# A change to a kernel

A Trainium2 kernel in raw Bass. Each change is traced through the code before it is run; then its result is given, and at the end why.

## The inputs

From the reference program:

~~~python
D_MODEL = 1024
BATCH = 1
SEQ = 1024
DEPTH = 1
HEAD_DIM = 64
N_HEADS = D_MODEL // HEAD_DIM
D_MIX = N_HEADS * HEAD_DIM
H_FOX = 3 * N_HEADS // 8
H_GDN = 3 * N_HEADS // 8
H_GLA = N_HEADS - H_FOX - H_GDN
FOX_DIM = H_FOX * HEAD_DIM
GDN_DIM = H_GDN * HEAD_DIM
GLA_DK = HEAD_DIM // 2
GLA_DV = HEAD_DIM
GLA_K_DIM = H_GLA * GLA_DK
GLA_V_DIM = H_GLA * GLA_DV
GLA_RANK = 16
GLA_TAU = 16.0
CONV_K = 4
Q_BLOCK = 128
CHUNK = 64
N_GROUPS = 4
EXPERTS_PER_GROUP = 8
N_EXPERTS = N_GROUPS * EXPERTS_PER_GROUP
TOP_K = 2
D_EXPERT = D_MODEL // 2
MOE_BLOCK = 128
RMS_EPS = 1e-6
N_IN = 3 * FOX_DIM + H_FOX + 4 * GDN_DIM + 2 * H_GDN + 2 * GLA_K_DIM + 2 * GLA_V_DIM + GLA_RANK
F32 = jnp.float32
kernel_name = 'hybrid_fox_gdn_gla_hier_moe'
_drawn_inputs = setup_inputs
def setup_inputs(seed: int = 0) -> dict:
    key = jax.random.key(seed)
    ks = jax.random.split(key, 24)
    L = DEPTH
    def normal(k, shape, scale):
        return jax.random.normal(k, shape, F32) * scale
    def gain(k, shape):
        return 1.0 + 0.1 * jax.random.normal(k, shape, F32)
    dt = jnp.exp(jax.random.uniform(ks[9], (L, H_GDN), F32, math.log(1e-3), math.log(1e-1)))
    return {
        'x': normal(ks[0], (BATCH, SEQ, D_MODEL), 1.0),
        'attn_norm': gain(ks[1], (L, D_MODEL)),
        'w_in': normal(ks[2], (L, D_MODEL, N_IN), D_MODEL ** -0.5),
        'fox_q_norm': gain(ks[3], (L, HEAD_DIM)),
        'fox_k_norm': gain(ks[4], (L, HEAD_DIM)),
        'fox_f_bias': jax.random.uniform(ks[5], (L, H_FOX), F32, 1.0, 4.0),
        'fox_o_norm': gain(ks[6], (L, HEAD_DIM)),
        'gdn_conv': normal(ks[7], (L, CONV_K, 3 * GDN_DIM), CONV_K ** -0.5),
        'gdn_a_log': jnp.log(jax.random.uniform(ks[8], (L, H_GDN), F32, 1.0, 16.0)),
        'gdn_dt_bias': dt + jnp.log(-jnp.expm1(-dt)),
        'gdn_o_norm': gain(ks[10], (L, HEAD_DIM)),
        'gla_w_a2': normal(ks[11], (L, GLA_RANK, GLA_K_DIM), GLA_RANK ** -0.5),
        'gla_b_a': normal(ks[12], (L, GLA_K_DIM), 0.1),
        'gla_o_norm': gain(ks[13], (L, GLA_DV)),
        'w_out': normal(ks[14], (L, D_MIX, D_MODEL), D_MIX ** -0.5),
        'ffn_norm': gain(ks[15], (L, D_MODEL)),
        'w_router_group': normal(ks[16], (L, D_MODEL, N_GROUPS), D_MODEL ** -0.5),
        'b_router_group': normal(ks[17], (L, N_GROUPS), 0.01),
        'w_router_expert': normal(ks[18], (L, D_MODEL, N_EXPERTS), D_MODEL ** -0.5),
        'b_router_expert': normal(ks[19], (L, N_EXPERTS), 0.01),
        'w_expert_gate': normal(ks[20], (L, N_EXPERTS, D_MODEL, D_EXPERT), D_MODEL ** -0.5),
        'w_expert_up': normal(ks[21], (L, N_EXPERTS, D_MODEL, D_EXPERT), D_MODEL ** -0.5),
        'w_expert_down': normal(ks[22], (L, N_EXPERTS, D_EXPERT, D_MODEL), D_EXPERT ** -0.5),
    }
def setup_inputs(seed=0):
    import zlib
    import numpy as np
    out = dict(_drawn_inputs(seed))
    spreads = {}
    factors = {'gla_b_a': 2.997, 'b_router_group': 5.972, 'b_router_expert': 4.442}
    for name, (base, spread) in spreads.items():
        noise = np.random.default_rng([zlib.crc32(name.encode()), seed]).standard_normal(out[name].shape)
        drawn = base * np.exp(spread * noise) if base else spread * noise
        out[name] = jnp.asarray(drawn.astype(out[name].dtype))
    for name, factor in factors.items():
        out[name] = (out[name] * factor).astype(out[name].dtype)
    return out
~~~

## The kernel

This version passes the check below. Parts that the changes do not touch are left out, as marked.

~~~python
from contextlib import ExitStack
import concourse.bass as bass
from concourse import mybir
P = 128
S = 1024
D = 1024
KD = D // P
NT = S // P
HD = 64
H_FOX, H_GDN, H_GLA = 6, 6, 4
FOX, GDN = H_FOX * HD, H_GDN * HD
DK, GK, GV = 32, 128, 256
RANK = 16
NG, EPG, NE = 4, 8, 32
DE = 512
# ... lines 16 to 25 left out
AX = mybir.AxisListType
# ... lines 27 to 50 left out
        self.eng, self.sem, self.n = eng, sem, 0
    def done(self, ins):
        self.n += 1
        ins.then_inc(self.sem, 1)
        self.eng.wait_ge(self.sem, self.n)
def trunk_kernel(nc, x, w_in, w_out, w_router, w_a2, w_g, w_u, w_d, params, consts, masks, out, dump=None, upto=99):
# ... lines 57 to 59 left out
    def sb(name, shape, dt=F32, c=None):
        names[name] = names.get(name, -1) + 1
        name += f"_{names[name]}" if names[name] else ""
        return (c or ctx).enter_context(nc.sbuf_tensor(name, shape, dt))
    phase_sems = [None]
    def sem(name):
        handle = nc.alloc_semaphore(name)
        if phase_sems[0] is not None:
            phase_sems[0].append(handle)
        return handle
# ... lines 70 to 76 left out
    with ctx:
        PS = ctx.enter_context(nc.psum_tensor("PS", [P, 8, 512], F32))
# ... lines 79 to 81 left out
        eps = sb("eps", [P, 1])
        wring = [sb(f"wring{i}", [P, KD, 512]) for i in range(3)]
        hT = sb("hT", [P, KD, S])
        mix = sb("mix", [P, NT, D])
# ... lines 86 to 88 left out
        ident, U, L, ones = (kc[:, i, :] for i in (K_ID, K_U, K_L, K_ONE))
        identb, mask_q, mask_incl, mask_strict, before = (km[:, i, :] for i in range(5))
        def par(name):
            a, b = PC[name]
            return prm[:, a:b]
# ... lines 94 to 125 left out
        with ExitStack() as c, nc.Block() as block:
# ... lines 127 to 173 left out
            def _(pe):
                pe.wait_ge(const_loaded, 48)
                for n in range(NT):
                    pe.wait_ge(h_ready, n + 1)
                    for b in range(2):
                        if n >= 2:
                            pe.wait_ge(hT_ready, 2 * (n - 2) + b + 1)
                        for k in range(4):
                            kk = 4 * b + k
# ... lines 183 to 186 left out
        with ExitStack() as fc:
# ... lines 188 to 190 left out
            with ExitStack() as c, nc.Block() as block:
# ... lines 192 to 206 left out
                dstep, astep = sem("f_dve_step"), sem("f_act_step")
# ... lines 208 to 252 left out
                def _(act):
# ... lines 254 to 261 left out
                    def evac(u):
                        ch, n = UNITS[u]
                        dst = qT if ch == CH_Q else kT
# ... lines 265 to 284 left out
                def _(dve):
# ... lines 286 to 293 left out
                    dve.tensor_tensor(fx[:, :, :], fmin[:, :, :], fexp[:, :, :], ALU.subtract).then_inc(lf_ready, 1)
# ... lines 295 to 321 left out
            with ExitStack() as c, nc.Block() as block:
# ... lines 323 to 332 left out
                p_turned, pT_ready, pv_ready, o_ready = sem("p_turned"), sem("pT_ready"), sem("pv_ready"), sem("o_ready")
                osq_ready, oss_ready, orr_ready, on_ready = sem("osq"), sem("oss"), sem("orr"), sem("on")
                dstep, astep = sem("a_dve_step"), sem("a_act_step")
# ... lines 336 to 342 left out
                def _(pe):
# ... lines 344 to 369 left out
                    def pv(u):
                        n, h = ATT[u]
                        i = u % 2
                        if u >= 2:
                            pe.wait_ge(o_ready, u - 1)
# ... lines 375 to 389 left out
                def norm_act(act, st, n):
                    act.wait_ge(o_ready, H_FOX * (n + 1))
                    if n >= 1:
                        act.wait_ge(on_ready, n)
                    act.activation(sq[:, :], mix[:, n, 0:FOX], ACT.Square).then_inc(osq_ready, 1)
                    act.wait_ge(oss_ready, n + 1)
                    st.done(act.activation(rr[:, :], ss[:, :], ACT.Ln, bias=eps[:, :], scale=1.0 / HD))
                    act.activation(rr[:, :], rr[:, :], ACT.Exp, scale=-0.5).then_inc(orr_ready, 1)
                @block.scalar
                def _(act):
                    st = Steps(act, astep)
                    for u, (n, h) in enumerate(ATT):
# ... lines 402 to 404 left out
                        if u >= 2:
                            act.wait_ge(pv_ready, u - 1)
                            act.wait_ge(o_ready, u - 1)
# ... lines 408 to 414 left out
                def _(dve):
                    st = Steps(dve, dstep)
                    def norm(n):
# ... lines 418 to 423 left out
                        dve.tensor_tensor(o, o, par("fox_o").unsqueeze(1).to_broadcast([P, H_FOX, HD]), ALU.mult)\
                           .then_inc(on_ready, 1)
                    def finish(u):
# ... lines 427 to 438 left out
                        dve.tensor_scalar(mix[:, n, h * HD:(h + 1) * HD], PS[:, 6 + i, 0:HD], rden[:, i:i + 1], None,
                                          ALU.mult).then_inc(o_ready, 1)
                    for u, (n, h) in enumerate(ATT):
# ... lines 442 to 445 left out
                        st.done(dve.tensor_reduce(mx[:, i:i + 1], lg, AX.X, ALU.max))
                        dve.tensor_scalar(mx[:, i:i + 1], mx[:, i:i + 1], -float(HD) ** -0.5, None, ALU.mult).then_inc(mx_ready, 1)
                        if u >= 1:
                            finish(u - 1)
                        if h == H_FOX - 1 and n >= 1:
                            norm(n - 1)
                    finish(len(ATT) - 1)
                    norm(NT - 1)
# ... lines 454 to 460 stand in the diff
            bias_j = sb("bias_j", N6, c=gc)
            beta, s_w, s_kd, s_q = (sb(n_, N6, c=gc) for n_ in ("beta", "s_w", "s_kd", "s_q"))
            e_last = sb("e_last", [P, NT, H_GDN // 2], c=gc)
            with ExitStack() as c, nc.Block() as block:
                new_phase(c)
                raw = sb("raw", [P, 2, S + 3], c=c)
                conv = sb("conv", [P, 2, S], c=c)
                sqT = sb("sqT", [P, S], c=c)
                ab = sb("ab", [P, NT, 2 * H_GDN], c=c)
                lnr = sb("lnr", [P, NT, 2 * H_GDN], c=c)
                t1, t2, t3 = (sb(n_, [P, NT, 2 * H_GDN], c=c) for n_ in ("t1", "t2", "t3"))
                ealog = sb("ealog", [P, H_GDN], c=c)
# ... lines 473 to 475 left out
                dstep, astep, pads = sem("g_dve_step"), sem("g_act_step"), sem("pads")
# ... lines 477 to 516 left out
                def _(act):
                    st = Steps(act, astep)
                    def silu(g):
                        act.wait_ge(conv_ready, g + 1)
                        act.activation(qkvT[:, g, :], conv[:, g % 2, :], ACT.Silu).then_inc(silu_ready, 1)
                        if g < 6:
# ... lines 523 to 525 left out
                            act.activation(sqT[:, :], qkvT[:, g, :], ACT.Square).then_inc(sqT_ready, 1)
# ... lines 527 to 538 left out
                    for n in range(NT):
                        act.wait_ge(gate_proj, n + 1)
                        st.done(act.activation(sgate[:, n, :], PS[:, 4 + n % 2, 0:GDN], ACT.Silu))
                        act.activation(ab[:, n, :], PS[:, 4 + n % 2, GDN:W_GAB], ACT.Copy).then_inc(gate_ready, 1)
# ... lines 543 to 549 left out
                    act.activation(ealog[:, :], par("a_log"), ACT.Exp).then_inc(sc_act, 1)
# ... lines 551 to 557 left out
                def _(dve):
# ... lines 559 to 573 left out
                    a, b = ab[:, :, 0:H_GDN], ab[:, :, H_GDN:12]
                    dt = par("dt_bias").unsqueeze(1).to_broadcast([P, NT, H_GDN])
                    st.done(dve.tensor_tensor(t1[:, :, 0:H_GDN], a, dt, ALU.add))
                    dve.tensor_copy(t1[:, :, H_GDN:12], b).then_inc(sc_dve, 1)
                    dve.wait_ge(sc_dve, 1)
                    st.done(dve.tensor_scalar(t3[:, :, 0:H_GDN], t1[:, :, 0:H_GDN], 0.0, None, ALU.max))
                    st.done(dve.tensor_scalar(t3[:, :, H_GDN:12], t1[:, :, H_GDN:12], 0.0, None, ALU.min))
                    dve.wait_ge(sc_act, 1)
                    st.done(dve.tensor_tensor(t3[:, :, 0:H_GDN], t3[:, :, 0:H_GDN], t2[:, :, 0:H_GDN], ALU.add))
                    st.done(dve.tensor_tensor(t3[:, :, H_GDN:12], t3[:, :, H_GDN:12], t2[:, :, H_GDN:12], ALU.subtract))
                    st.done(dve.tensor_scalar(ealog[:, :], ealog[:, :], -1.0, None, ALU.mult))
                    dve.tensor_tensor(g_[:, :, :], t3[:, :, 0:H_GDN],
                                      ealog[:, :].unsqueeze(1).to_broadcast([P, NT, H_GDN]), ALU.mult).then_inc(sc_dve, 1)
                    lb = t3[:, :, H_GDN:12]
                    import math
                    st.done(dve.tensor_scalar(row_q[:, :, :], lnr[:, :, 0:6], -0.5, -0.5 * math.log(HD), ALU.mult, ALU.add))
                    st.done(dve.tensor_scalar(t2[:, :, 0:6], lnr[:, :, 6:12], -0.5, None, ALU.mult))
                    lnrk = t2[:, :, 0:6]
                    st.done(dve.tensor_tensor(row_a[:, :, :], lb, lnrk, ALU.add))
                    dve.wait_ge(sc_pe, 1)
                    d, dl = (PS[:, 7, 48 * j:48 * j + 48].rearrange("p (n h) -> p n h", n=NT) for j in range(2))
                    st.done(dve.tensor_copy(beta[:, :, :], lb))
                    st.done(dve.tensor_tensor(bias_j[:, :, :], lnrk, d, ALU.subtract))
# ... lines 597 to 644 stand in the diff
                                for a in range(3):
                                    h = 2 * a + s
                                    o = PS[:, b, a * P:(a + 1) * P]
                                    pe.matmul(o, g_[:, n, h:h + 1].to_broadcast([P, P]), U, start=True, stop=False)
                                    pe.matmul(o, row[:, n, h:h + 1].to_broadcast([P, P]), ident, start=False, stop=False)
                                    mm = pe.matmul(o, identb, mask, start=False, stop=True)
                                mm.then_inc(dbc, 1)
                        for j in range(2):
                            for s in range(2):
                                b = (6 + s) if j == 0 else s
                                if j == 1:
                                    pe.wait_ge(kv_ready, 2 * n + s + 1)
                                for a in range(3):
                                    hs = slice(64 * s, 64 * s + 64)
                                    rhs = qkvT[hs, 3 + a, t] if j == 0 else qkvT[hs, a, t]
                                    mm = pe.matmul(PS[:, b, a * P:(a + 1) * P], qkvT[hs, 3 + a, t], rhs, start=True, stop=True)
# ... lines 661 to 718 stand in the diff
                            if n >= 1:
# ... lines 720 to 829 stand in the diff
            slr = sb("slr", [P, NT, GV], c=lc)
            qlT, klT, bT = (sb(n_, [P, S], c=lc) for n_ in ("qlT", "klT", "bT"))
            with ExitStack() as c, nc.Block() as block:
                new_phase(c)
                wa2 = sb("wa2", [RANK, GK], c=c)
                la1T = sb("la1T", [RANK, S], c=c)
                lx, le, lm_ = (sb(n_, [P, NT, GK], c=c) for n_ in ("lx", "le", "lmin"))
                wa2_loaded, lproj, l_ready, nproj, n_ready = (sem(n_) for n_ in ("wa2_loaded", "lproj", "l_ready", "nproj", "n_ready"))
                la_mm, lx_ready, ls_act, ls_ready, b_mm, b_ready = (sem(n_) for n_ in ("la_mm", "lx_ready", "ls_act", "ls_ready", "b_mm", "b_ready"))
                dstep, astep = sem("l_dve_step"), sem("l_act_step")
# ... lines 840 to 844 left out
                def _(pe):
                    chunk_ready(pe, CH_L)
                    for j, (a, w) in enumerate(((2 * GK, RANK), (0, GK), (GK, GK))):
# ... lines 848 to 874 left out
                def _(act):
                    st = Steps(act, astep)
                    act.preload_act_table_set("silu_and_others")
                    for j, dst in enumerate((la1T, qlT, klT)):
                        for b in range(2):
                            act.wait_ge(lproj, 2 * j + b + 1)
                            w = RANK if j == 0 else P
                            act.activation(dst[:, 512 * b:512 * b + 512], PS[0:w, 2 * (j % 2) + b, :], ACT.Copy).then_inc(l_ready, 1)
# ... lines 883 to 890 left out
                    act.activation(le[:, :, :], le[:, :, :], ACT.Ln, bias=1.0).then_inc(ls_act, 1)
                    act.wait_ge(b_mm, 1)
                    for b in range(2):
                        act.activation(bT[:, 512 * b:512 * b + 512], PS[:, 6 + b, :], ACT.Copy, scale=1.0 / 16).then_inc(b_ready, 1)
                @block.vector
                def _(dve):
# ... lines 897 to 905 left out
                    dve.tensor_tensor(lx[:, :, :], lm_[:, :, :], le[:, :, :], ALU.subtract).then_inc(ls_ready, 1)
                    go = par("gla_o").unsqueeze(1).to_broadcast([P, NT * H_GLA, HD])
                    sg = slr[:, :, :].rearrange("p n (h d) -> p (n h) d", d=HD)
# ... lines 909 to 911 left out
            with ExitStack() as c, nc.Block() as block:
# ... lines 913 to 921 left out
                osq = sb("osq", [P, NT, GV], c=c)
                oss, orr = sb("loss", [P, NT * H_GLA], c=c), sb("lorr", [P, NT * H_GLA], c=c)
                diff_ready, e_ready, qk_ready, sc_mm, sc_done = (sem(n_) for n_ in ("diff_ready", "e_ready", "qk_ready", "sc_mm", "sc_done"))
                kd_turned, kdn_ready, o_mm, kv_mm, o_ready, S_ready = (sem(n_) for n_ in (
                    "lkd_turned", "kdn_ready", "lo_mm", "kv_mm", "lo_ready", "lS_ready"))
                sq_done, ss_done, rr_done = sem("lsq_done"), sem("lss_done"), sem("lrr_done")
                dstep = sem("m_dve_step")
                astep = sem("m_act_step")
                LV = 7
# ... lines 931 to 934 left out
                def _(pe):
                    for l in range(LV + 1):
                        for n in range(NT):
                            pe.wait_ge(qk_ready, min(l + 1, LV + 1))
# ... lines 939 to 943 left out
                            for h in range(H_GLA):
                                hs = slice(DK * h, DK * h + DK)
# ... lines 946 to 948 left out
                    for n in range(NT):
                        t = slice(n * P, (n + 1) * P)
                        pe.wait_ge(qk_ready, LV + 2)
                        if n == 0:
                            pe.wait_ge(sc_done, (LV + 1) * NT)
                        pe.wait_ge(o_ready, n) if n else None
                        if n:
                            pe.wait_ge(kdn_ready, n)
                            pe.wait_ge(S_ready, n + 1)
                        pe.transpose(PS[:, 0, 0:P], kdT[:, t], ident).then_inc(kd_turned, 1)
                        pe.wait_ge(S_ready, n + 1)
# ... lines 960 to 963 left out
                        mm.then_inc(o_mm, 1)
# ... lines 965 to 967 left out
                def _(act):
                    st = Steps(act, astep)
                    for l in range(LV + 2):
                        act.wait_ge(diff_ready, l + 1)
                        act.activation(el_[:, :], el_[:, :], ACT.Exp).then_inc(e_ready, 1)
                    for n in range(NT):
# ... lines 974 to 976 left out
                        act.activation(kdn[:, :], PS[:, 0, 0:P], ACT.Copy).then_inc(kdn_ready, 1)
                        act.wait_ge(o_mm, n + 1)
                        act.activation(mix[:, n, FOX + GDN:D], PS[:, 1 + n % 2, 0:GV], ACT.Copy, scale=float(DK) ** -0.5)\
                           .then_inc(o_ready, 1)
                    act.wait_ge(o_ready, NT)
                    act.activation(osq[:, :, :], mix[:, :, FOX + GDN:D], ACT.Square).then_inc(sq_done, 1)
                    act.wait_ge(ss_done, 1)
                    st.done(act.activation(orr[:, :], oss[:, :], ACT.Ln, bias=eps[:, :], scale=1.0 / HD))
                    act.activation(orr[:, :], orr[:, :], ACT.Exp, scale=-0.5).then_inc(rr_done, 1)
                @block.vector
                def _(dve):
# ... lines 988 to 991 left out
                    def scores(u):
# ... lines 993 to 995 left out
                        src = PS[:, 4 * (u % 2):4 * (u % 2) + 4, 0:P]
# ... lines 997 to 1043 left out
        with ExitStack() as c, nc.Block() as block:
# ... lines 1045 to 1058 left out
            astep = sem("o_act_step")
# ... lines 1060 to 1170 left out
        with ExitStack() as c, nc.Block() as block:
# ... lines 1172 to 1179 left out
            pre, rank, ov, cum, big = rt("pre", NT, NE), rt("rank", NT, NE), rt("ov", NE), rt("cum", 2, NE), rt("big", NT, NE)
# ... lines 1181 to 1187 left out
            dstep = sem("r_dve_step")
# ... lines 1189 to 1299 left out
        with ExitStack() as c, nc.Block() as block:
# ... lines 1301 to 1305 left out
            sg = sb("sg", [P, DE], c=c)
# ... lines 1307 to 1317 left out
            def _(sp):
                def load(j, e, i):
                    src = (w_g, w_u, w_d)[j]
                    src = src[e] if isinstance(e, int) else src[bass.ds(e, 1), :, :].rearrange("o a b -> (o a) b")
                    dst = (wg_s[:, :, :], wu_s[:, :, :], wd_s)[j]
# ... lines 1323 to 1492 left out
def dump_now(nc, dump, key, env):
    for name, dst in dump.items():
        k, t = name.split("_", 1)
        if k == key:
            s = nc.alloc_semaphore("dump_" + name)
            with nc.Block() as block:
                @block.sync
                def _(sp):
                    src = env[t]
                    src = src[tuple(slice(0, w) for w in dst.shape)]
# ... lines 1503 to 1562 left out
~~~

## The check

Each version is built for the chip and then run in the instruction-level simulator with its race detector on. The run must end, and the outputs must be finite and agree with the reference within bounds. A version can fail by a data race, a semaphore race, a deadlock, NaN or inf, wrong values, a read of memory that it has not written, or a refusal by the build. The simulator fills memory that was never written with NaN and refuses most reads of bytes that still belong to an earlier tile. The race detector takes semaphore waits and drains, with what follows from them, as order. Queue order serves between TensorE's matmuls and transposes, except in the row-tile case below; on another engine it does not order a compute instruction's write after an earlier compute instruction's read, whatever the distance. It also counts as data races, when nothing orders them, two engines on one PSUM bank and 32-partition quadrant, reads included; two matmuls from different row tiles of one tiling mode into one bank and quadrant; and two Pool instructions in which different Q7 cores both read or both write the same 16 partitions, the cores being counted from each operand's start partition. A wait on an engine's compute instruction covers its earlier compute instructions. Most reads of SBUF or PSUM bytes last written under another tensor's name are refused, padding included.

## Change 1, to the kernel above

~~~diff
--- before.py
+++ after.py
@@ -454,7 +454,7 @@
         dump_now(nc, dump, "G", locals())
         with ExitStack() as gc:
             qkvT = sb("qkvT", [P, 9, S], c=gc)
-            sgate = sb("sgate", [P, NT, GDN], c=gc)
+            sgate = mix[:, :, FOX:FOX + GDN]
             N6 = [P, NT, H_GDN]
             g_ = sb("g_log", N6, c=gc)
             row_a, row_q = sb("row_a", N6, c=gc), sb("row_q", N6, c=gc)
@@ -597,48 +597,57 @@
                     st.done(dve.tensor_tensor(s_w[:, :, :], row_a[:, :, :], d, ALU.add))
                     st.done(dve.tensor_tensor(s_kd[:, :, :], lnrk, dl, ALU.add))
                     dve.tensor_tensor(s_q[:, :, :], row_q[:, :, :], d, ALU.add).then_inc(sc_dve, 1)
-                    go = par("gdn_o").unsqueeze(1).to_broadcast([P, NT * H_GDN, HD])
-                    sg = sgate[:, :, :].rearrange("p n (h d) -> p (n h) d", d=HD)
-                    st.done(dve.tensor_tensor(sg, sg, go, ALU.mult))
+                    go = par("gdn_o").unsqueeze(1).to_broadcast([P, H_GDN, HD])
+                    for n in range(NT):
+                        sg = sgate[:, n, :].rearrange("p (h d) -> p h d", d=HD)
+                        st.done(dve.tensor_tensor(sg, sg, go, ALU.mult))
             dump_now(nc, dump, "H", locals())
             with ExitStack() as c, nc.Block() as block:
                 new_phase(c)
                 kn, vn = sb("kn", [P, GDN], c=c), sb("vn", [P, GDN], c=c)
-                rv, rw, kd = (sb(n_, [P, GDN], c=c) for n_ in ("rv", "rw", "kd"))
-                M6 = [P, 2, 3, P]
-                AT, IT, X, Y, M, T1 = (sb(n_, M6, c=c) for n_ in ("AT", "IT", "X", "Y", "M", "T1"))
+                rv, rw, kd = (sb(n_, [P, 2, GDN], c=c) for n_ in ("rv", "rw", "kd"))
+                AT, X, M = (sb(n_, [P, 2, 3, P], c=c) for n_ in ("AT", "X", "M"))
+                IT, Y = (sb(n_, [P, 2, 2, 3, P], c=c) for n_ in ("IT", "Y"))
+                T1 = sb("T1", [P, 2, 3, HD], c=c)
                 wTn = sb("wTn", [P, 3, P], c=c)
                 vnew = sb("vnew", [P, 2, 3, HD], c=c)
                 St = sb("St", [P, 3, HD], c=c)
-                otmp = sb("otmp", [P, GDN], c=c)
+                ob, osq = sb("ob", [P, GDN], c=c), sb("gosq", [P, GDN], c=c)
                 oss, orr = sb("oss", [P, H_GDN], c=c), sb("orr", [P, H_GDN], c=c)
-                kv_turned, kv_ready, sc_ready = sem("kv_turned"), sem("kv_ready"), sem("sc_ready")
-                dbc, gam_ready, kk, AT_ready = sem("dbc"), sem("gam_ready"), sem("kk"), sem("AT_ready")
-                M_ready, XY_ready, T1_mm, T1_ready, D_mm = sem("M_ready"), sem("XY_ready"), sem("T1_mm"), sem("T1_ready"), sem("D_mm")
-                M0_turned, w_mm, w_ready, v_mm, v_ready, o_mm, o_ready = (sem(n_) for n_ in (
-                    "M0_turned", "w_mm", "w_ready", "v_mm", "v_ready", "o_mm", "go_ready"))
-                S_ready, os_act, oss_rdy, orr_rdy, on_ready = (sem(n_) for n_ in ("S_ready", "os_act", "oss_rdy", "orr_rdy", "gon_ready"))
-                dstep, astep, pstep = sem("h_dve_step"), sem("h_act_step"), sem("h_pool_step")
+                kv_turned, kv_ready, sc_ready, dbc, gam_ready, kk, AT_ready = (sem(n_) for n_ in (
+                    "kv_turned", "kv_ready", "sc_ready", "dbc", "gam_ready", "kk", "AT_ready"))
+                M_ready, M0_turned, X_ready, Y_ready = (sem(n_) for n_ in ("M_ready", "M0_turned", "X_ready", "Y_ready"))
+                T1_mm, T1_ready, D_mm, YT_mm = (sem(n_) for n_ in ("T1_mm", "T1_ready", "D_mm", "YT_mm"))
+                w_mm, w_ready, v_mm, v_ready, o_mm, o_ready, S_ready = (sem(n_) for n_ in (
+                    "w_mm", "w_ready", "v_mm", "v_ready", "o_mm", "go_ready", "S_ready"))
+                os_act, oss_rdy, orr_rdy, on_ready = (sem(n_) for n_ in ("os_act", "oss_rdy", "orr_rdy", "gon_ready"))
+                dstep, astep = sem("h_dve_step"), sem("h_act_step")
                 LV = 7
+                B_X, B_W, B_V, B_O, B_OI = (0, 1), 2, (3, 4), (5, 6), 7
                 def slots(ap, s):
                     return ap.rearrange("p (a s) -> p s a", s=2)[:, s, :]
                 def hcols(ap, s):
                     return ap.rearrange("p (a s d) -> p s a d", s=2, d=HD)[:, s, :, :]
-                def bank3(b):
-                    return PS[:, b, 0:3 * P].rearrange("p (a t) -> p a t", a=3)
+                def bank3(b, w=P):
+                    return PS[:, b, 0:3 * w].rearrange("p (a t) -> p a t", a=3)
+                def lower(ap, l):
+                    return ap.rearrange("p (b u w) -> p b u w", u=2, w=1 << l)[:, :, 0, :]
+                def lv(n, l, s):
+                    return 2 * (LV - 1) * n + 2 * (l - 1) + s + 1
                 @block.sync
                 def _(sp):
                     load_chunk(sp, 9)
                 @block.tensor
                 def _(pe):
-                    for n in range(NT):
+                    def pre(n):
                         t = slice(n * P, (n + 1) * P)
                         if n >= 1:
-                            pe.wait_ge(S_ready, n + 1)
-                            pe.wait_ge(o_ready, n)
-                        for j, b in ((0, 0), (1, 1)):
+                            pe.wait_ge(Y_ready, lv(n, 0, 1))
+                        if n >= 2:
+                            pe.wait_ge(S_ready, n)
+                        for j in range(2):
                             for a in range(3):
-                                mm = pe.transpose(PS[:, b, a * P:(a + 1) * P], qkvT[:, 3 + 3 * j + a, t], ident)
+                                mm = pe.transpose(PS[:, j, a * P:(a + 1) * P], qkvT[:, 3 + 3 * j + a, t], ident)
                             mm.then_inc(kv_turned, 1)
                         for s in range(2):
                             for b, row, mask in ((2 + s, row_a, mask_strict), (4 + s, row_q, mask_incl)):
@@ -661,58 +670,95 @@
                                 mm.then_inc(kk, 1)
                         for s in range(2):
                             pe.wait_ge(M_ready, 2 * LV * n + s + 1)
-                            pe.wait_ge(gam_ready, 4 * n + 2 + s)
+                            pe.wait_ge(AT_ready, 4 * n + 3 + s)
                             for a in range(3):
-                                mm = pe.transpose(PS[:, 2 + s, a * P:(a + 1) * P], M[:, s, a, :], ident)
+                                mm = pe.transpose(PS[:, s, a * P:(a + 1) * P], M[:, s, a, :], ident)
                             mm.then_inc(M0_turned, 1)
-                        for l in range(1, LV):
+                    def level(n, l, scan_part):
+                        for s in range(2):
+                            pe.wait_ge(M_ready, 2 * LV * n + 2 * l + s + 1)
+                            pe.wait_ge(X_ready, 2 * LV * n + 2 * (l - 1) + s + 1)
+                            if l > 1:
+                                pe.wait_ge(Y_ready, lv(n, l - 1, s))
+                            for a in range(3):
+                                mm = pe.matmul(PS[:, s, a * HD:(a + 1) * HD], M[:, s, a, :], lower(X[:, s, a, :], l), start=True, stop=True)
+                            mm.then_inc(T1_mm, 1)
+                        scan_part(0)
+                        for s in range(2):
+                            pe.wait_ge(T1_ready, lv(n, l, s))
+                            for a in range(3):
+                                mm = pe.matmul(PS[:, s, a * HD:(a + 1) * HD], Y[:, n % 2, s, a, :], T1[:, s, a, :], start=True, stop=True)
+                            mm.then_inc(D_mm, 1)
+                        scan_part(1)
+                        for s in range(2):
+                            pe.wait_ge(X_ready, 2 * LV * n + 2 * l + s + 1)
+                            for a in range(3):
+                                mm = pe.transpose(PS[:, s, a * P:(a + 1) * P], X[:, s, a, :], ident)
+                            mm.then_inc(YT_mm, 1)
+                    def scan(n, part):
+                        t, i = slice(n * P, (n + 1) * P), n % 2
+                        if part == 0:
+                            pe.wait_ge(Y_ready, lv(n, LV - 1, 1))
+                            pe.wait_ge(sc_ready, 3 * n + 3)
                             for s in range(2):
-                                pe.wait_ge(M_ready, 2 * LV * n + 2 * l + s + 1)
-                                pe.wait_ge(XY_ready, 2 * LV * n + 2 * (l - 1) + s + 1)
                                 for a in range(3):
-                                    mm = pe.matmul(PS[:, s, a * P:(a + 1) * P], M[:, s, a, :], X[:, s, a, :], start=True, stop=True)
-                                mm.then_inc(T1_mm, 1)
-                            for s in range(2):
-                                pe.wait_ge(T1_ready, 2 * (LV - 1) * n + 2 * (l - 1) + s + 1)
-                                for a in range(3):
-                                    if l < LV - 1:
-                                        pe.matmul(PS[:, 2 + s, a * P:(a + 1) * P], Y[:, s, a, :], T1[:, s, a, :], start=True, stop=True)
-                                    mm = pe.matmul(PS[:, 4 + s, a * P:(a + 1) * P], T1[:, s, a, :], Y[:, s, a, :], start=True, stop=True)
-                                mm.then_inc(D_mm, 1)
-                        for s in range(2):
-                            pe.wait_ge(XY_ready, 2 * LV * (n + 1) - 1 + s)
-                            pe.wait_ge(sc_ready, 3 * n + 3)
+                                    h = 2 * a + s
+                                    mm = pe.matmul(PS[64 * s:64 * s + 64, B_W, a * P:(a + 1) * P], rw[:, i, h * HD:(h + 1) * HD],
+                                                   Y[:, i, s, a, :], start=True, stop=True)
+                            mm.then_inc(w_mm, 1)
+                        if part in (1, 2):
+                            s = part - 1
+                            pe.wait_ge(w_ready, 2 * n + 2)
+                            pe.wait_ge(S_ready, n + 1)
                             for a in range(3):
                                 h = 2 * a + s
-                                mm = pe.matmul(PS[64 * s:64 * s + 64, s, a * P:(a + 1) * P], rw[:, h * HD:(h + 1) * HD], Y[:, s, a, :],
-                                               start=True, stop=True)
-                            mm.then_inc(w_mm, 1)
-                        for s in range(2):
-                            pe.wait_ge(w_ready, 2 * n + s + 1)
-                            if s == 0:
-                                pe.wait_ge(S_ready, n + 1)
-                            for a in range(3):
-                                h = 2 * a + s
-                                o = PS[:, 2 + s, a * HD:(a + 1) * HD]
-                                pe.matmul(o, Y[:, s, a, :], rv[:, h * HD:(h + 1) * HD], start=True, stop=False)
+                                o = PS[:, B_V[s], a * HD:(a + 1) * HD]
+                                pe.matmul(o, Y[:, i, s, a, :], rv[:, i, h * HD:(h + 1) * HD], start=True, stop=False)
                                 mm = pe.matmul(o, wTn[64 * s:64 * s + 64, a, :], St[64 * s:64 * s + 64, a, :], start=False, stop=True)
                             mm.then_inc(v_mm, 1)
-                        for s in range(2):
-                            for a in range(3):
-                                hs = slice(64 * s, 64 * s + 64)
-                                mm = pe.matmul(PS[:, 4 + s, a * HD:(a + 1) * HD], qkvT[hs, a, t], St[hs, a, :], start=True, stop=True)
+                        if part == 3:
+                            for s in range(2):
+                                for a in range(3):
+                                    hs = slice(64 * s, 64 * s + 64)
+                                    mm = pe.matmul(PS[:, B_O[s], a * HD:(a + 1) * HD], qkvT[hs, a, t], St[hs, a, :], start=True, stop=True)
                             mm.then_inc(o_mm, 1)
-                        for s in range(2):
+                        if part in (4, 5):
+                            s = part - 4
                             pe.wait_ge(v_ready, 2 * n + s + 1)
                             for a in range(3):
                                 h = 2 * a + s
-                                pe.matmul(PS[:, 6, (3 * s + a) * HD:(3 * s + a + 1) * HD], IT[:, s, a, :], vnew[:, s, a, :], start=True, stop=True)
-                                mm = pe.matmul(PS[64 * s:64 * s + 64, 7, a * HD:(a + 1) * HD], kd[:, h * HD:(h + 1) * HD], vnew[:, s, a, :],
+                                pe.matmul(PS[:, B_OI, (3 * s + a) * HD:(3 * s + a + 1) * HD], IT[:, i, s, a, :], vnew[:, s, a, :], start=True, stop=True)
+                                mm = pe.matmul(PS[64 * s:64 * s + 64, B_W, a * HD:(a + 1) * HD], kd[:, i, h * HD:(h + 1) * HD], vnew[:, s, a, :],
                                                start=True, stop=True)
                             mm.then_inc(o_mm, 1)
+                    for n in range(NT):
+                        pre(n)
+                        for l in range(1, LV):
+                            level(n, l, lambda part: scan(n - 1, 2 * (l - 1) + part) if n and l < 4 else None)
+                    for part in range(6):
+                        scan(NT - 1, part)
                 @block.scalar
                 def _(act):
                     st = Steps(act, astep)
+                    def scan(n, part):
+                        if part == 1:
+                            act.wait_ge(w_mm, n + 1)
+                            for s in range(2):
+                                hs = slice(64 * s, 64 * s + 64)
+                                act.activation(wTn[hs, :, :], PS[hs, B_W, 0:3 * P].rearrange("p (a t) -> p a t", a=3), ACT.Copy, scale=-1.0)\
+                                   .then_inc(w_ready, 1)
+                        if part == 2:
+                            for s in range(2):
+                                act.wait_ge(v_mm, 2 * n + s + 1)
+                                act.activation(vnew[:, s, :, :].rearrange("p a d -> p (a d)"), PS[:, B_V[s], 0:3 * HD], ACT.Copy)\
+                                   .then_inc(v_ready, 1)
+                        if part == 4:
+                            act.wait_ge(o_ready, n + 1)
+                            act.activation(osq[:, :], ob[:, :], ACT.Square).then_inc(os_act, 1)
+                        if part == 5:
+                            act.wait_ge(oss_rdy, n + 1)
+                            st.done(act.activation(orr[:, :], oss[:, :], ACT.Ln, bias=eps[:, :], scale=1.0 / HD))
+                            act.activation(orr[:, :], orr[:, :], ACT.Exp, scale=-0.5).then_inc(orr_rdy, 1)
                     for n in range(NT):
                         for j, dst in enumerate((kn, vn)):
                             act.wait_ge(kv_turned, 2 * n + j + 1)
@@ -720,110 +766,109 @@
                                 act.wait_ge(sc_ready, 3 * n)
                             act.activation(dst[:, :], PS[:, j, 0:GDN], ACT.Copy).then_inc(kv_ready, 1)
                         for s in range(2):
-                            for j, dst in enumerate((AT, IT)):
+                            for j in range(2):
+                                dst = IT[:, n % 2, s] if j else AT[:, s]
                                 act.wait_ge(dbc, 4 * n + 2 * s + j + 1)
                                 if n >= 1:
                                     act.wait_ge(M_ready, 2 * LV * n)
-                                    act.wait_ge(o_mm, 4 * n)
+                                if n >= 2:
+                                    act.wait_ge(o_mm, 3 * (n - 1))
                                 for a in range(3):
                                     h = 2 * a + s
-                                    i = act.activation(dst[:, s, a, :], PS[:, 2 + 2 * j + s, a * P:(a + 1) * P], ACT.Exp,
+                                    i = act.activation(dst[:, a, :], PS[:, 2 + 2 * j + s, a * P:(a + 1) * P], ACT.Exp,
                                                        bias=bias_j[:, n, h:h + 1])
                                 i.then_inc(gam_ready, 1)
                         for l in range(1, LV):
                             for s in range(2):
-                                act.wait_ge(T1_mm, 2 * (LV - 1) * n + 2 * (l - 1) + s + 1)
+                                act.wait_ge(T1_mm, lv(n, l, s))
                                 if l > 1 or n >= 1:
-                                    act.wait_ge(D_mm, 2 * (LV - 1) * n + 2 * (l - 2) + s + 1)
-                                act.activation(T1[:, s, :, :], bank3(s), ACT.Copy).then_inc(T1_ready, 1)
-                        for s in range(2):
-                            act.wait_ge(w_mm, 2 * n + s + 1)
-                            hs = slice(64 * s, 64 * s + 64)
-                            act.activation(wTn[hs, :, :], PS[hs, s, 0:3 * P].rearrange("p (a t) -> p a t", a=3), ACT.Copy, scale=-1.0)\
-                               .then_inc(w_ready, 1)
-                        for s in range(2):
-                            act.wait_ge(v_mm, 2 * n + s + 1)
-                            act.activation(vnew[:, s, :, :].rearrange("p a d -> p (a d)"), PS[:, 2 + s, 0:3 * HD], ACT.Copy)\
-                               .then_inc(v_ready, 1)
-                        act.wait_ge(o_ready, n + 1)
-                        if n >= 1:
-                            act.wait_ge(on_ready, n)
-                        act.activation(otmp[:, :], mix[:, n, FOX:FOX + GDN], ACT.Square).then_inc(os_act, 1)
-                        act.wait_ge(oss_rdy, n + 1)
-                        st.done(act.activation(orr[:, :], oss[:, :], ACT.Ln, bias=eps[:, :], scale=1.0 / HD))
-                        act.activation(orr[:, :], orr[:, :], ACT.Exp, scale=-0.5).then_inc(orr_rdy, 1)
+                                    act.wait_ge(D_mm, lv(n, l - 1, s))
+                                act.activation(T1[:, s, :, :], bank3(s, HD), ACT.Copy).then_inc(T1_ready, 1)
+                            for s in range(2):
+                                act.wait_ge(YT_mm, lv(n, l, s))
+                                act.activation(Y[:, n % 2, s, :, :], bank3(s), ACT.Copy).then_inc(Y_ready, 1)
+                            if n:
+                                scan(n - 1, l)
+                    for part in range(1, 6):
+                        scan(NT - 1, part)
                 @block.gpsimd
                 def _(pool):
                     for n in range(NT):
                         def bc(t):
                             return t[:, n, :].unsqueeze(2).to_broadcast([P, H_GDN, HD])
                         def v3(t):
-                            return t[:, :].rearrange("p (h d) -> p h d", d=HD)
+                            return t.rearrange("p (h d) -> p h d", d=HD)
                         pool.wait_ge(kv_ready, 2 * n + 2)
-                        if n >= 1:
-                            pool.wait_ge(o_mm, 4 * n)
-                        pool.tensor_tensor(v3(rw), v3(kn), bc(s_w), ALU.mult).then_inc(sc_ready, 1)
-                        pool.tensor_tensor(v3(kd), v3(kn), bc(s_kd), ALU.mult).then_inc(sc_ready, 1)
-                        pool.tensor_tensor(v3(rv), v3(vn), bc(beta), ALU.mult).then_inc(sc_ready, 1)
+                        if n >= 2:
+                            pool.wait_ge(o_mm, 3 * (n - 1))
+                        for dst, src, by in ((rw, kn, s_w), (kd, kn, s_kd), (rv, vn, beta)):
+                            pool.tensor_tensor(v3(dst[:, n % 2, :]), v3(src[:, :]), bc(by), ALU.mult).then_inc(sc_ready, 1)
                         for l in range(LV):
                             for s in range(2):
                                 pool.wait_ge(AT_ready, 4 * n + s + 1)
                                 if l == 0 and n >= 1:
-                                    pool.wait_ge(T1_mm, 2 * (LV - 1) * n)
+                                    pool.wait_ge(T1_mm, lv(n, 0, 1))
                                 if l == 1:
                                     pool.wait_ge(M0_turned, 2 * n + s + 1)
-                                    pool.wait_ge(XY_ready, 2 * LV * n + s + 1)
+                                    pool.wait_ge(X_ready, 2 * LV * n + s + 1)
                                 if l > 1:
-                                    pool.wait_ge(T1_mm, 2 * (LV - 1) * n + 2 * (l - 2) + s + 1)
+                                    pool.wait_ge(T1_mm, lv(n, l - 1, s))
                                 lm = kc[:, K_LM + l, :].unsqueeze(1).to_broadcast([P, 3, P])
                                 pool.tensor_tensor(M[:, s, :, :], AT[:, s, :, :], lm, ALU.mult).then_inc(M_ready, 1)
                 @block.vector
                 def _(dve):
                     st = Steps(dve, dstep)
-                    st.done(dve.memset(St[:, :, :], 0.0))
+                    dve.memset(St[:, :, :], 0.0).then_inc(S_ready, 1)
                     idb3 = ident.unsqueeze(1).to_broadcast([P, 3, P])
+                    def scan(n, part):
+                        if part == 3:
+                            dve.wait_ge(o_mm, 3 * n + 3)
+                            if n >= 1:
+                                dve.wait_ge(on_ready, n)
+                            for s in range(2):
+                                o = hcols(ob[:, :], s)
+                                st.done(dve.tensor_tensor(o, bank3(B_O[s], HD),
+                                                          slots(s_q[:, n, :], s).unsqueeze(2).to_broadcast([P, 3, HD]), ALU.mult))
+                                i = dve.tensor_tensor(o, o, PS[:, B_OI, 3 * s * HD:3 * (s + 1) * HD].rearrange("p (a d) -> p a d", a=3), ALU.add)
+                                st.done(i) if s == 0 else i.then_inc(o_ready, 1)
+                            dve.wait_ge(S_ready, n + 1)
+                            st.done(dve.tensor_tensor(St[:, :, :], St[:, :, :], e_last[:, n, :].unsqueeze(2).to_broadcast([P, 3, HD]), ALU.mult))
+                            dve.tensor_tensor(St[:, :, :], St[:, :, :], bank3(B_W, HD), ALU.add).then_inc(S_ready, 1)
+                        if part == 4:
+                            dve.wait_ge(os_act, n + 1)
+                            dve.tensor_reduce(oss[:, :], osq[:, :].rearrange("p (h d) -> p h d", d=HD), AX.X, ALU.add).then_inc(oss_rdy, 1)
+                        if part == 5:
+                            dve.wait_ge(orr_rdy, n + 1)
+                            o = ob[:, :].rearrange("p (h d) -> p h d", d=HD)
+                            st.done(dve.tensor_tensor(o, o, orr[:, :].unsqueeze(2).to_broadcast([P, H_GDN, HD]), ALU.mult))
+                            dve.tensor_tensor(sgate[:, n, :], ob[:, :], sgate[:, n, :], ALU.mult).then_inc(on_ready, 1)
                     for n in range(NT):
                         for s in range(2):
                             dve.wait_ge(gam_ready, 4 * n + 2 * s + 1)
                             dve.wait_ge(kk, 4 * n + s + 1)
-                            if n >= 1:
-                                dve.wait_ge(M_ready, 2 * LV * n)
                             dve.tensor_tensor(AT[:, s, :, :], bank3(6 + s), AT[:, s, :, :], ALU.mult).then_inc(AT_ready, 1)
                         for s in range(2):
                             dve.wait_ge(gam_ready, 4 * n + 2 * s + 2)
                             dve.wait_ge(kk, 4 * n + 2 + s + 1)
-                            dve.tensor_tensor(IT[:, s, :, :], bank3(s), IT[:, s, :, :], ALU.mult).then_inc(AT_ready, 1)
+                            it = IT[:, n % 2, s, :, :]
+                            dve.tensor_tensor(it, bank3(s), it, ALU.mult).then_inc(AT_ready, 1)
+                        if n >= 2:
+                            dve.wait_ge(o_mm, 3 * (n - 1))
                         for s in range(2):
                             dve.wait_ge(M_ready, 2 * LV * n + s + 1)
-                            st.done(dve.tensor_tensor(Y[:, s, :, :], idb3, M[:, s, :, :], ALU.subtract))
+                            st.done(dve.tensor_tensor(Y[:, n % 2, s, :, :], idb3, M[:, s, :, :], ALU.subtract))
                             dve.wait_ge(M0_turned, 2 * n + s + 1)
-                            dve.tensor_tensor(X[:, s, :, :], idb3, bank3(2 + s), ALU.subtract).then_inc(XY_ready, 1)
+                            dve.tensor_tensor(X[:, s, :, :], idb3, bank3(s), ALU.subtract).then_inc(X_ready, 1)
                         for l in range(1, LV):
                             for s in range(2):
-                                dve.wait_ge(D_mm, 2 * (LV - 1) * n + 2 * (l - 1) + s + 1)
-                                if l < LV - 1:
-                                    st.done(dve.tensor_tensor(X[:, s, :, :], X[:, s, :, :], bank3(2 + s), ALU.subtract))
-                                dve.tensor_tensor(Y[:, s, :, :], Y[:, s, :, :], bank3(4 + s), ALU.subtract).then_inc(XY_ready, 1)
-                        if n == 0:
-                            st.done(dve.tensor_copy(otmp[:, 0:1], eps[:, :]))
-                            dve.memset(St[:, :, :], 0.0).then_inc(S_ready, 1)
-                        dve.wait_ge(o_mm, 4 * n + 4)
-                        for s in range(2):
-                            o = hcols(mix[:, n, FOX:FOX + GDN], s)
-                            st.done(dve.tensor_tensor(o, PS[:, 4 + s, 0:3 * HD].rearrange("p (a d) -> p a d", a=3),
-                                                      slots(s_q[:, n, :], s).unsqueeze(2).to_broadcast([P, 3, HD]), ALU.mult))
-                            i = dve.tensor_tensor(o, o, PS[:, 6, 3 * s * HD:3 * (s + 1) * HD].rearrange("p (a d) -> p a d", a=3), ALU.add)
-                            st.done(i) if s == 0 else i.then_inc(o_ready, 1)
-                        dve.wait_ge(o_ready, n + 1)
-                        st.done(dve.tensor_tensor(St[:, :, :], St[:, :, :], e_last[:, n, :].unsqueeze(2).to_broadcast([P, 3, HD]), ALU.mult))
-                        dve.tensor_tensor(St[:, :, :], St[:, :, :], PS[:, 7, 0:3 * HD].rearrange("p (a d) -> p a d", a=3), ALU.add)\
-                           .then_inc(S_ready, 1)
-                        dve.wait_ge(os_act, n + 1)
-                        dve.tensor_reduce(oss[:, :], otmp[:, :].rearrange("p (h d) -> p h d", d=HD), AX.X, ALU.add).then_inc(oss_rdy, 1)
-                        dve.wait_ge(orr_rdy, n + 1)
-                        o = mix[:, n, FOX:FOX + GDN].rearrange("p (h d) -> p h d", d=HD)
-                        st.done(dve.tensor_tensor(o, o, orr[:, :].unsqueeze(2).to_broadcast([P, H_GDN, HD]), ALU.mult))
-                        dve.tensor_tensor(mix[:, n, FOX:FOX + GDN], mix[:, n, FOX:FOX + GDN], sgate[:, n, :], ALU.mult).then_inc(on_ready, 1)
+                                dve.wait_ge(D_mm, lv(n, l, s))
+                                xl = X[:, s, :, :].rearrange("p a (b u w) -> p (a b) u w", u=2, w=1 << l)[:, :, 0, :]
+                                d = PS[:, s, 0:3 * HD].rearrange("p (c w) -> p c w", w=1 << l)
+                                dve.tensor_tensor(xl, xl, d, ALU.subtract).then_inc(X_ready, 1)
+                            if n:
+                                scan(n - 1, l)
+                    for part in range(1, 6):
+                        scan(NT - 1, part)
         dump_now(nc, dump, "I", locals())
         with ExitStack() as lc:
             vl = sb("vl", [P, NT, GV], c=lc)
~~~

### Trace

**1. Hunks in order.**
- Hunk 1: `sgate` becomes the view `mix[:, :, FOX:FOX + GDN]` instead of a buffer of its own.
- Hunk 2: the `go` multiply becomes one instruction per `n`. `rv`, `rw`, `kd`, `IT` and `Y` get two slots, `T1` shrinks to 64 columns, `ob` and `gosq` replace `otmp`. `XY_ready` gives way to `X_ready` and `Y_ready`, and `YT_mm` is new. Banks are fixed as X 0/1, W 2, V 3/4, O 5/6, OI 7. TensorE's loop becomes `pre(n)`.
- Hunk 3: `level(n, l, scan_part)` and `scan(n, part)` on TensorE. In the fourth hunk ScalarE and VectorE get `scan(n - 1, l)` after each level, and Pool's waits follow.

**2. Space and the gate view.** Per partition, `sgate` frees 8·384·4 = 12288 bytes. The additions are 3·1536 for `rv`, `rw`, `kd`, 2·3072 for `IT` and `Y`, and 1536 for the second output scratch; `T1` gives back 1536. That is 10752 bytes against 12288, so nothing grows. ScalarE writes every `sgate[:, n, :]` before `ealog`, and the VectorE multiply stands after `dve.wait_ge(sc_act, 1)`. Each new per-`n` multiply is closed by `st.done`. The view is written before it is read.

**3. Is the narrowed level still the same arithmetic?** `T1 = M.T @ lower(X)` takes the even column blocks of width `1 << l`: 64 columns per head. `D = Y.T @ T1`, and VectorE subtracts it from the same even blocks. In `M.T` a level's mask couples an odd block of rows to an even block of columns, and X is block diagonal at that width, so the correction is zero in odd columns. For l = 1, `xl` has 3·32 = 96 runs of 2, and `d` is 192/2 = 96 runs of 2. For l = 6 it is 3 runs of 64 on both sides. Shapes and values agree. The rhs of three dimensions against a flat output of 64 columns has equal counts; the Trainium skill does not say more of that form.

**4. Counters.** Per chunk: `X_ready` 2 + 12 = 14, `M_ready` 14, `Y_ready`, `T1_mm`, `D_mm` and `YT_mm` 12 each. `lv(n, l, s) = 12n + 2(l-1) + s + 1`, so `lv(1, 0, 1) = 12`, the full count of chunk 0. `w_mm` rises once per chunk, since its increment stands outside the `s` loop, and the consumer waits for `n + 1`. `o_mm` rises once in part 3 and once each in parts 4 and 5, which is 3, matching `3 * n + 3`.

**5. Chunk 0, banks 0 and 1.** Transposes fill banks 0 and 1, `kv_ready` frees them, `kk` for j = 1 reuses them, and `AT_ready` 3 and 4 free them for the transposed M. `X_ready` 1 and 2 free them for T1, `T1_ready` for D, `X_ready` 3 and 4 for the transpose of X, and `Y_ready` for the next level. With n = 0 the lambda returns None, so no scan part runs. VectorE's in-place write of X at a later level waits for `D_mm`, whose matmul waited on the earlier X through `X_ready`, so the write has a semaphore path from the earlier instruction. Chunk 0 runs to its end: `YT_mm` = 12, `Y_ready` = 12.

**6. Chunk 1, `pre(1)`.** TensorE waits `Y_ready` 12, which is met. Banks 2 to 7 have been released, because the ScalarE and VectorE reads of chunk 0 precede the Y copies through the semaphores. `S_ready` is not asked for at n = 1. ScalarE's `M_ready` 14 and Pool's `T1_mm` 12 are met. The M transposes wait `AT_ready` 7 and 8, so all gam reads are done before the scan reuses bank 2.

**7. Chunk 1, level 1, on TensorE.** The order in `level` is: T1 matmuls, `scan_part(0)`, D matmuls, `scan_part(1)`, then the transposes that raise `YT_mm`. At l = 1 the lambda gives `scan(0, 0)` and `scan(0, 1)`.
- `scan(0, 0)`: waits `Y_ready` ≥ lv(0, 6, 1) = 12 and `sc_ready` ≥ 3, both met; it issues the `rw` matmuls and raises `w_mm` to 1.
- D: waits `T1_ready` 13 and 14, which ScalarE supplies from its first loop of the level.
- `scan(0, 1)`: `pe.wait_ge(w_ready, 2 * n + 2)` with n = 0, so `w_ready` ≥ 2.

Who raises `w_ready`, and when?

**8. Chunk 1, level 1, on ScalarE.** The level body copies T1 for both `s`, then runs `act.wait_ge(YT_mm, lv(n, l, s))` with the Y copy for both `s`, and only after that `if n: scan(n - 1, l)`. The sole producer of `w_ready` is ScalarE's `scan(n, 1)`, reached here as `scan(0, 1)` after the Y loop. The first wait in the Y loop is `YT_mm` ≥ lv(1, 1, 0) = 12 + 0 + 0 + 1 = 13. Chunk 0 left `YT_mm` at 12.

So TensorE stands before its transposes waiting for `w_ready` 2, which is still 0. ScalarE stands at `YT_mm` 13, before the two copies that would raise `w_ready`. Can the transposes pass the wait? They follow it in TensorE's own stream, and the only reordering that the Trainium skill's TensorE page grants is pulling LDWEIGHTS ahead; matmuls stay in program order. Can another engine raise either counter? No other `then_inc(w_ready` or `then_inc(YT_mm` is printed, and both names are created in this block by the printed code. VectorE finishes X for level 1 (`X_ready` 17 and 18), passes `scan(0, 1)`, which is empty for it, and stops at `D_mm` of level 2. Pool stops at `T1_mm`. Nothing breaks the cycle.

**9. Remaining places.** At l = 2 TensorE's `scan(0, 3)` comes before the transposes, but it waits on nothing from ScalarE. At l = 3, `scan(0, 4)` and `scan(0, 5)` need `v_ready`, which ScalarE raises at the end of level 2, so those would be met. Only part 1 is placed in the same level as its ScalarE producer and ahead of what ScalarE waits for.

Row tiles: bank 6 takes row tile 0 from `kk` and row tile 64 from part 3. Between them stand `AT_ready` in one direction and `S_ready` in the other. The two-slot reuse of `IT`, `Y`, `rw` and `rv` is guarded by `o_mm` ≥ 3(n-1).

**10. Weighing.** No race or uninitialised read shows in chunk 0 or in the opening of chunk 1. The circular wait of steps 7 and 8 depends on no timing: it is fixed by program order on two in-order queues. The remaining doubt is a build refusal of some access pattern, which nothing printed supports. The forecast is a hang in the GDN scan block at chunk 1, level 1.

Verdict before the run: it deadlocks (chance of passing: 3 in 100).

### Result

The version deadlocked.

~~~text
DeadlockException: Deadlock detected!
simulate(): machine quiescent with 22 timeline(s) still parked — deadlock:
  core 0 I-3780: parked on SemWait { wait: SyncWait { sync_type: semaphore, id: 121, ant_name: Some("w_ready"), wait_mode: sem_ge_imm, wait_value: Some(2), wait_reg: None }, receive_overhead_ns: 12 }
  core 0 I-5788: parked on SemWait { wait: SyncWait { sync_type: semaphore, id: 119, ant_name: Some("YT_mm"), wait_mode: sem_ge_imm, wait_value: Some(13), wait_reg: None }, receive_overhead_ns: 8 }
  core 0 I-6559: parked on SemWait { wait: SyncWait { sync_type: semaphore, id: 116, ant_name: Some("T1_mm"), wait_mode: sem_ge_imm, wait_value: Some(15), wait_reg: None }, receive_overhead_ns: 35 }
  core 0 I-6951: parked on SemWait { wait: SyncWait { sync_type: semaphore, id: 118, ant_name: Some("D_mm"), wait_mode: sem_ge_imm, wait_value: Some(15), wait_reg: None }, receive_overhead_ns: 7 }
[cut]
~~~

## Trying a fix

Steps 7 and 8 found this fault: I-3780 is TensorE in `scan(0, 1)` at `w_ready` 2, I-5788 ScalarE at `YT_mm` 13; I-6559 and I-6951 are Pool and VectorE behind them. ScalarE must serve the scan between its T1 and Y copies.

~~~diff
--- before.py
+++ after.py
@@ -785,9 +785,9 @@
                                     act.wait_ge(D_mm, lv(n, l - 1, s))
                                 act.activation(T1[:, s, :, :], bank3(s, HD), ACT.Copy).then_inc(T1_ready, 1)
+                            if n:
+                                scan(n - 1, l)
                             for s in range(2):
                                 act.wait_ge(YT_mm, lv(n, l, s))
                                 act.activation(Y[:, n % 2, s, :, :], bank3(s), ACT.Copy).then_inc(Y_ready, 1)
-                            if n:
-                                scan(n - 1, l)
                     for part in range(1, 6):
                         scan(NT - 1, part)
~~~

At level 1 `w_mm` precedes D, so ScalarE raises `w_ready` before it needs `YT_mm`. At level 2 both `v_mm` increments precede the transposes; at levels 4 and 5 `o_ready` and `oss_rdy` come from VectorE's previous level, which needs no later Y copy. Counts and space stay. The risk is a race or wrong value in the scan, which no run has reached; slots and banks look guarded, so passing is likely. Chance of passing: 85 in 100.

The patched version passed the check.

The pass confirms that all the scan slots of chunks 1 to 7 now finish with acceptable values; the patched version was not run on a chip. The cycle is cured, and the interleaving is kept. The try's "must serve" is too strong: asking for `w_ready` after the transposes would also break the cycle. Its "no run has reached" is not exact either: in the first run TensorE had passed `scan(0, 0)` and stood in `scan(0, 1)`. Only part 1 needed moving; parts 2, 4 and 5 now also stand before the Y copies, but the `v_mm`, `o_ready` and `oss_rdy` that they wait for precede the same level's `YT_mm` anyway.

## Why change 1 failed

The rule is the code's: two in-order streams must not each hold, behind a wait, the increment for which the other waits. Before the change, ScalarE copied `wTn` and TensorE asked for `w_ready` after the level loop, so neither wait stood in front of the increments of that chunk's levels. The Trainium skill's page on debugging hangs lists an unsatisfiable set of semaphore waits as a cause of hangs, so a chip would hang too (not run).

The trace in hindsight. The forecast of a hang was right, and steps 7 and 8 decided it by running level 1 of chunk 1 on both engines. The counts of step 4 hold. So does step 9's "Only part 1": part 2 asks for `w_ready` a level after its producer, and parts 4 and 5 ask for `v_ready` a level after theirs.

The first run settles step 10's doubt about a build refusal, since the simulator ran the program into chunk 1. The patched version's pass shows no second fault behind the hang.

To carry over. When one chunk's work is interleaved into another's levels on several in-order engines, write down for each slot where every waited-on increment stands in its producer's stream. Check that the producer reaches it without needing anything that the waiting engine issues later.
